# A change to a kernel

A Trainium2 kernel in Tile. Each change is traced through the code before it is run; then its result is given, and at the end why.

## The reference

~~~python
import jax, jax.numpy as jnp
from jax import lax
import numpy as np
D_MODEL = 1024
BATCH = 1
SEQ = 2048
DEPTH = 1
HEAD_DIM = 64
MIX_WIDTH = D_MODEL
FOX_HEADS = (MIX_WIDTH // 2) // HEAD_DIM
SWA_Q_HEADS = (MIX_WIDTH // 2) // HEAD_DIM
SWA_KV_HEADS = 2
SWA_GROUP = SWA_Q_HEADS // SWA_KV_HEADS
WINDOW = 128
Q_BLOCK = 128
ROPE_THETA = 10000.0
RMS_EPS = 1e-6
FOX_W = FOX_HEADS * HEAD_DIM
SWA_W = SWA_Q_HEADS * HEAD_DIM
SWA_KV_W = SWA_KV_HEADS * HEAD_DIM
IN_SIZES = (FOX_W, FOX_W, FOX_W, FOX_HEADS, FOX_W, SWA_W, SWA_KV_W, SWA_KV_W, SWA_W)
IN_WIDTH = FOX_W * 4 + FOX_HEADS + SWA_W * 2 + SWA_KV_W * 2
kernel_name = "hybrid_fox_swa_sink_parallel_heads"
def rms_norm(x, g):
    xf = x.astype(jnp.float32)
    y = xf * lax.rsqrt(jnp.mean(xf * xf, axis=-1, keepdims=True) + RMS_EPS)
    return (y * g.astype(jnp.float32)).astype(x.dtype)
def rope(x, positions):
    half = HEAD_DIM // 2
    inv_freq = ROPE_THETA ** (-jnp.arange(half, dtype=jnp.float32) / half)
    ang = positions.astype(jnp.float32)[..., None] * inv_freq
    cos = jnp.cos(ang)[:, :, None, :]
    sin = jnp.sin(ang)[:, :, None, :]
    xf = x.astype(jnp.float32)
    x1, x2 = xf[..., :half], xf[..., half:]
    return jnp.concatenate([x1 * cos - x2 * sin, x2 * cos + x1 * sin], axis=-1).astype(x.dtype)
def forgetting_attention(q, k, v, f_logit):
    B, S, H, d = q.shape
    nb = S // Q_BLOCK
    cum = jnp.cumsum(jax.nn.log_sigmoid(f_logit.astype(jnp.float32)), axis=1)
    cum = cum.transpose(0, 2, 1)
    kh = k.transpose(0, 2, 1, 3)
    vh = v.transpose(0, 2, 1, 3)
    q_blocks = q.transpose(0, 2, 1, 3).reshape(B, H, nb, Q_BLOCK, d).transpose(2, 0, 1, 3, 4)
    c_blocks = cum.reshape(B, H, nb, Q_BLOCK).transpose(2, 0, 1, 3)
    key_pos = jnp.arange(S)
    scale = d ** -0.5
    def one_block(args):
        qb, cb, n = args
        s = jnp.einsum('bhqd,bhkd->bhqk', qb, kh, preferred_element_type=jnp.float32) * scale
        s = s + cb[..., None] - cum[:, :, None, :]
        q_pos = n * Q_BLOCK + jnp.arange(Q_BLOCK)
        causal = key_pos[None, :] <= q_pos[:, None]
        s = jnp.where(causal, s, -jnp.inf)
        p = jax.nn.softmax(s, axis=-1)
        return jnp.einsum('bhqk,bhkd->bhqd', p.astype(vh.dtype), vh)
    out = lax.map(one_block, (q_blocks, c_blocks, jnp.arange(nb)))
    return out.transpose(1, 0, 3, 2, 4).reshape(B, S, H * d)
def sliding_window_sink_attention(q, k, v, sinks):
    B, S, _, d = q.shape
    nb = S // Q_BLOCK
    qb = q.reshape(B, nb, Q_BLOCK, SWA_KV_HEADS, SWA_GROUP, d)
    def with_prev(t):
        t = t.reshape(B, nb, Q_BLOCK, SWA_KV_HEADS, d)
        prev = jnp.pad(t[:, :-1], ((0, 0), (1, 0), (0, 0), (0, 0), (0, 0)))
        return jnp.concatenate([prev, t], axis=2)
    kk, vv = with_prev(k), with_prev(v)
    s = jnp.einsum('bnqhgd,bnshd->bnhgqs', qb, kk, preferred_element_type=jnp.float32) * (d ** -0.5)
    i = jnp.arange(Q_BLOCK)[:, None]
    j = jnp.arange(2 * Q_BLOCK)[None, :]
    rel = i + Q_BLOCK - j
    band = (rel >= 0) & (rel < WINDOW)
    valid_blk = (jnp.arange(nb)[:, None, None] > 0) | (j[None] >= Q_BLOCK)
    mask = band[None] & valid_blk
    s = jnp.where(mask[None, :, None, None], s, -jnp.inf)
    sink = jnp.broadcast_to(
        sinks.astype(jnp.float32).reshape(SWA_KV_HEADS, SWA_GROUP)[None, None, :, :, None, None],
        s.shape[:-1] + (1,))
    p = jax.nn.softmax(jnp.concatenate([s, sink], axis=-1), axis=-1)[..., :-1]
    out = jnp.einsum('bnhgqs,bnshd->bnqhgd', p.astype(vv.dtype), vv)
    return out.reshape(B, S, SWA_Q_HEADS * d)
def setup_inputs(seed: int = 0) -> dict:
    key = jax.random.key(seed)
    ks = jax.random.split(key, 12)
    x = jax.random.normal(ks[0], (BATCH, SEQ, D_MODEL), jnp.float32)
    c = jax.random.normal(ks[1], (BATCH, D_MODEL), jnp.float32)
    positions = jnp.broadcast_to(jnp.arange(SEQ, dtype=jnp.int32)[None, :], (BATCH, SEQ))
    w_ada = jax.random.normal(ks[2], (DEPTH, D_MODEL, 3 * D_MODEL), jnp.float32) * (0.5 * D_MODEL ** -0.5)
    b_ada = jax.random.normal(ks[3], (DEPTH, 3 * D_MODEL), jnp.float32) * 0.02
    g_pre = 1.0 + 0.1 * jax.random.normal(ks[4], (DEPTH, D_MODEL), jnp.float32)
    w_in = jax.random.normal(ks[5], (DEPTH, D_MODEL, IN_WIDTH), jnp.float32) * D_MODEL ** -0.5
    b_fgate = jax.random.uniform(ks[6], (DEPTH, FOX_HEADS), jnp.float32, 1.0, 4.0)
    sinks = jax.random.normal(ks[7], (DEPTH, SWA_Q_HEADS), jnp.float32)
    w_out = jax.random.normal(ks[8], (DEPTH, MIX_WIDTH, D_MODEL), jnp.float32) * MIX_WIDTH ** -0.5
    g_post = 1.0 + 0.1 * jax.random.normal(ks[9], (DEPTH, D_MODEL), jnp.float32)
    return {"x": x, "c": c, "positions": positions, "w_ada": w_ada, "b_ada": b_ada,
            "g_pre": g_pre, "w_in": w_in, "b_fgate": b_fgate, "sinks": sinks,
            "w_out": w_out, "g_post": g_post}
def reference(x, c, positions, w_ada, b_ada, g_pre, w_in, b_fgate, sinks, w_out, g_post):
    B, S, _ = x.shape
    split_points = [int(v) for v in np.cumsum(IN_SIZES)[:-1]]
    for l in range(DEPTH):
        mod = jax.nn.silu(c) @ w_ada[l] + b_ada[l]
        shift, scale, gate = jnp.split(mod, 3, axis=-1)
        h = rms_norm(x, g_pre[l]) * (1.0 + scale[:, None, :]) + shift[:, None, :]
        proj = h @ w_in[l]
        qa, ka, va, fa, za, qb, kb, vb, zb = jnp.split(proj, split_points, axis=-1)
        oa = forgetting_attention(
            qa.reshape(B, S, FOX_HEADS, HEAD_DIM),
            ka.reshape(B, S, FOX_HEADS, HEAD_DIM),
            va.reshape(B, S, FOX_HEADS, HEAD_DIM),
            fa + b_fgate[l])
        oa = oa * jax.nn.silu(za)
        qb = rope(qb.reshape(B, S, SWA_Q_HEADS, HEAD_DIM), positions)
        kb = rope(kb.reshape(B, S, SWA_KV_HEADS, HEAD_DIM), positions)
        ob = sliding_window_sink_attention(qb, kb, vb.reshape(B, S, SWA_KV_HEADS, HEAD_DIM), sinks[l])
        ob = ob * jax.nn.silu(zb)
        y = jnp.concatenate([oa, ob], axis=-1) @ w_out[l]
        x = x + gate[:, None, :] * rms_norm(y, g_post[l])
    return x
_drawn_inputs = setup_inputs
def setup_inputs(seed=0):
    import zlib
    import numpy as np
    out = dict(_drawn_inputs(seed))
    spreads = {}
    factors = {'sinks': 8.0}
    for name, (base, spread) in spreads.items():
        noise = np.random.default_rng([zlib.crc32(name.encode()), seed]).standard_normal(out[name].shape)
        drawn = base * np.exp(spread * noise) if base else spread * noise
        out[name] = __import__('jax').numpy.asarray(drawn.astype(out[name].dtype))
    for name, factor in factors.items():
        out[name] = (out[name] * factor).astype(out[name].dtype)
    return out
~~~

## The kernel

This version passes the check below. Parts that the changes do not touch are left out, as marked.

~~~python
import math
from contextlib import ExitStack
import concourse.bass as bass
import concourse.tile as tile
from concourse import mybir
from concourse.bass_isa import ReduceOp
from concourse.masks import make_identity
from concourse._compat import with_exitstack
F32 = mybir.dt.float32
F16 = mybir.dt.float16
BF16 = mybir.dt.bfloat16
I16 = mybir.dt.int16
# ... lines 13 to 16 left out
P = 128
S = 2048
D = 1024
KT = D // P
NB = S // P
CH = 512
NCH = S // CH
HALF = 1024
EPS = 1e-6
PS_SCALE = 2.0 ** -25
NEG = -1.0e30
# ... lines 28 to 32 left out
XM, XR, VW = 66, 69, 129
# ... lines 34 to 54 left out
):
    nc = tc.nc
    V, A, G, PE, SP = nc.vector, nc.scalar, nc.gpsimd, nc.tensor, nc.sync
# ... lines 58 to 66 left out
    const = ctx.enter_context(tc.tile_pool(name="const", bufs=1))
    small = ctx.enter_context(tc.tile_pool(name="small", bufs=4))
    o_d = [dram.tile([CH, D], F32, name="o_d0")] + [dram.tile([4, 2, P, D], F16, name=f"o_d{t}") for t in range(1, NCH)]
    z_d = dram.tile([KT, P, S], F32, name="z_d")
    mx_d = [dram.tile([P, 1], F32, name=f"mx_d{n}") for n in range(3)]
    def sm(n, tag):
        return small.tile([P, n], F32, tag=tag, name=tag)
    def pow2_floor(dst, src, bits_tag):
        t = sm(1, bits_tag)
        V.tensor_scalar(t[:], src, 1.0e-30, None, op0=ALU.max)
        V.tensor_scalar(dst.bitcast(I32), t[:].bitcast(I32), 0x7F800000, None, op0=ALU.bitwise_and)
    def rsqrt_mean(dst, ss, n, eng=None):
        for _ in rsqrt_parts(dst, ss, n, eng=eng):
            pass
    def rsqrt_parts(dst, ss, n, more=None, eng=None):
        W = eng or V
        v = sm(n, "rs_v")
        if more is None:
            V.tensor_scalar(v[:], ss, -0.5 / D, -0.5 * EPS, op0=ALU.mult, op1=ALU.add)
        else:
            V.scalar_tensor_tensor(v[:], ss, -0.5 / D, more, op0=ALU.mult, op1=ALU.add)
        y = sm(n, "rs_y")
        h = small.tile([P, n], I32, tag="rs_h", name="rs_h")
        V.tensor_scalar(h[:], v[:].bitcast(I32), 1, 0x3FFFFFFF, op0=ALU.logical_shift_right, op1=ALU.bitwise_and)
        V.tensor_scalar(y[:].bitcast(I32), h[:], -1, 0x5F3759DF - (1 << 22), op0=ALU.mult, op1=ALU.add)
        for it in range(3):
            yield
            t = sm(n, "rs_t")
            if n == 1:
                W.scalar_tensor_tensor(t[:], y[:], y[:], v[:], op0=ALU.mult, op1=ALU.mult)
            else:
                W.tensor_tensor(t[:], y[:], y[:], op=ALU.mult)
                W.tensor_tensor(t[:], t[:], v[:], op=ALU.mult)
            y2 = dst if it == 2 else sm(n, "rs_y")
            if eng is None:
                V.scalar_tensor_tensor(y2[:], t[:], 1.5, y[:], op0=ALU.add, op1=ALU.mult)
            else:
                W.tensor_scalar(t[:], t[:], 1.5, None, op0=ALU.add)
                W.tensor_tensor(y2[:], t[:], y[:], op=ALU.mult)
            y = y2
    def root_scale(dst, ss):
        h = small.tile([P, 1], I32, tag="rs_h", name="sc_h")
        V.tensor_scalar(h[:], ss.bitcast(I32), 1, None, op0=ALU.logical_shift_right)
# ... lines 110 to 118 left out
    def early_pool(name, bufs):
        return early.enter_context(tc.tile_pool(name=name, bufs=bufs, side="right", reuse_waits="tile"))
    xin, hst, vbw = early_pool("xin", 4), early_pool("hst", 3), early_pool("vbw", 1)
    trig = early_pool("trig", 1)
    swx = ExitStack()
    swc = swx.enter_context(tc.tile_pool(name="swc", bufs=1))
    hT = [(hpool if i < 2 else hlate).tile([P, 2, KT, CH], F16, name=f"hT{i}") for i in range(NCH)]
    cosT = swc.tile([P, S], F32, name="cosT")
    sinT = swc.tile([P, S], F32, name="sinT")
    pH = const.tile([P, 1], F32, name="pH")
# ... lines 129 to 137 stand in the diff
    dmask = const.tile([P, P], BF16, name="dmask")
    triu = const.tile([P, P], F32, name="triu")
    ones = const.tile([P, P], F32, name="ones")
    sil = const.tile([P, KT], F32, name="sil")
    kf = const.tile([P, 1], F32, name="kf")
    mxs = const.tile([P, 3], F32, name="mxs")
    bfg = const.tile([P, 8], F32, name="bfg")
    snk = const.tile([P, 8], F32, name="snk")
    fac8 = const.tile([P, KT], F32, name="fac8")
    wrt = const.tile([P, 1], F32, name="wrt")
    wsc = const.tile([P, KT], F32, name="wsc")
    ysc = const.tile([P, 1], F32, name="ysc")
    dgz = trig.tile([P, P], F32, name="dgz")
    def kappa(pw, name):
        kap = const.tile([P, 1], F32, name=f"kap_{name}")
# ... lines 153 to 178 left out
    def w_load(key, pieces, eng=None):
        raw = wpool.tile([P, KT, P], F32, tag="wraw", name=f"wr_{key}")
        o = 0
        for col0, n in pieces:
            (eng or G).dma_start(raw[:, :, o:o + n], w_in0[:, col0:col0 + n].rearrange("(k p) n -> p k n", p=P))
            o += n
        wq[key] = [raw]
    def w_load_kv():
        raw = vbw.tile([P, KT, P + VB], F32, tag="wraw", name="wr_kv")
        for o, col0, n in ((0, OFF_KB, 2 * P), (2 * P, OFF_FA, 8)):
            G.dma_start(raw[:, :, o:o + n], w_in0[:, col0:col0 + n].rearrange("(k p) n -> p k n", p=P))
        wq["kb"], wq["vb"] = [raw[:, :, 0:P]], [raw[:, :, P:]]
    def w_max(key):
        mx = sm(1, "w_mx")
# ... lines 193 to 195 left out
        G.dma_start(md[:], mx[:])
        wq[key].append(md)
    def w_back(key):
        mxr = mxp.tile([P, P], F32, tag="mxr", name="mxr")
        G.dma_start(mxr[:], wq[key].pop().rearrange("p o -> (p o)").partition_broadcast(P))
        wq[key].append(mxr)
    def w_scale(key):
# ... lines 203 to 206 left out
        else:
            mx2 = sm(1, "w_mx2")
            V.tensor_reduce(mx2[:], mxr[:], axis=AX.X, op=ALU.max)
        pw = sm(1, "w_pw")
# ... lines 211 to 213 left out
        sw = sm(1, "w_sw")
# ... lines 215 to 217 left out
    def w_high(key):
# ... lines 219 to 228 left out
        A.activation(whl[:, 0], raw[:], AF.Identity, scale=sw[:])
# ... lines 230 to 241 left out
    def o_store(on, pool, ci, rows_, cols_, eng, lag):
# ... lines 243 to 245 left out
        u0, u1 = rows_.start // P, rows_.stop // P
        oh = pool.tile([P, u1 - u0, 2, on.shape[-1]], F16, tag="oh", name="oh")
        def low():
            V.tensor_tensor(oh[:, :, 1], on, oh[:, :, 0], op=ALU.subtract)
            eng.dma_start(o_d[ci][u0:u1, :, :, cols_].rearrange("u n p c -> p (u n) c"),
                          oh[:].rearrange("p u n c -> p (u n) c"))
        after(lag, lambda: A.activation(oh[:, :, 0], on, AF.Copy))
# ... lines 253 to 256 left out
    def col(name):
        return const.tile([P, 1], F32, name=name)
    def w_done(key):
# ... lines 260 to 267 left out
        elif kind == "qb":
# ... lines 269 to 273 left out
            snd[key] = const.tile([P, 2], F32, name=f"snd_{key}")
            isc_ = sm(1, "w_sw")
# ... lines 276 to 289 left out
    def proj_units(key, ci, evac):
        st_ = {}
        def unit(k):
# ... lines 293 to 295 left out
            for n, (a, b) in enumerate(((0, 0), (0, 1), (1, 0))):
                PE.matmul(ps, whl[:, a, k, :], hT[ci][:, b, k, :],
# ... lines 298 to 301 left out
    def value_units(p, ci, vt):
        st_ = {}
        def unit(n_):
# ... lines 305 to 308 left out
            for k in range(2 * (n_ % 4), 2 * (n_ % 4) + 2):
                for n, (a, b) in enumerate(((0, 0), (1, 0), (0, 1))):
                    PE.matmul(ps[:, (u % 2) * 2 * P:(u % 2 + 1) * 2 * P], hT[ci][:, a, k, u * P:(u + 1) * P],
                              wv[p][:, b, k, :], start=(k == 0 and n == 0), stop=(k == KT - 1 and n == 2))
            if n_ % 8 == 7:
# ... lines 314 to 316 left out
                after(1, lambda: A.activation(hi, pv4, AF.Copy, scale=PS_SCALE))
# ... lines 318 to 324 left out
    def evac_z(kt, key, ci):
        def evac(ps, free):
            t = op_.tile([P, CH], F32, tag="tz", name="tz")
            def mul():
                V.scalar_tensor_tensor(t[:], t[:], 1.0, ps, op0=ALU.add, op1=ALU.mult)
                free()
                G.dma_start(z_d[kt, :, ci * CH:(ci + 1) * CH], t[:])
            after(1, lambda: A.activation(t[:], ps, AF.Tanh, scale=czs[key][:]))
# ... lines 333 to 335 left out
    def load_x(t):
        if t // 4 == 1:
            xt[t] = hT[3][:, (t % 4) // 2, 4 * (t % 2):4 * (t % 2) + 4, :].rearrange("p k n -> p (k n)").bitcast(F32)
        else:
            xt[t] = (xlate["pool"] if t >= 12 else xin).tile([P, D], F32, tag="xt", name=f"xt{t}")[:]
        SP.dma_start(xt[t], xs[t * P:(t + 1) * P, :])
    def squares(ci, us=range(4), eng=None):
        if ci not in rstd:
            rstd[ci] = sm(4, "ss"), sm(4, "rst")
        for u in us:
            junk = hst.tile([P, D], BF16, tag="junk", name="junk", bufs=1)
            x_, sum_ = xt[ci * 4 + u], rstd[ci][0][:, u:u + 1]
            if eng is None:
                A.activation(junk[:], x_, AF.Square, accum_out=sum_)
            else:
                eng.scalar_tensor_tensor(junk[:], x_, 1.0, x_, op0=ALU.mult, op1=ALU.mult, accum_out=sum_)
    def root(ci):
        ss, rst = rstd[ci]
        rsqrt_mean(rst, ss[:], 4, G if ci else None)
    def normal(ci, us=range(4)):
        for u in us:
            t, r = ci * 4 + u, rstd[ci][1][:, u:u + 1]
            if ci == 0:
                A.activation(xt[t], xt[t], AF.Copy, scale=r)
            else:
                V.tensor_scalar(xt[t], xt[t], r, None, op0=ALU.mult)
    def turn(ci, k, px=None):
        px = px or ps_x.tile([P, CH], F32, tag="x", name="px")
        for u in range(4):
            PE.transpose(px[:, u * P:(u + 1) * P], xt[ci * 4 + u][:, k * P:(k + 1) * P], ident[:])
        hf = hst.tile([P, CH], F32, tag="hf", name="hf")
        hi, lo = hT[ci][:, 0, k, :], hT[ci][:, 1, k, :]
        def scaled():
            for dst in ([hi] if k % 2 == 0 else []) + [hf[:]]:
                A.activation(dst, px[:], AF.Identity, scale=Gp[:, k:k + 1], bias=Shp[:, k:k + 1])
# ... lines 371 to 386 left out
    st = start.enter_context(tc.tile_pool(name="start", bufs=1, reuse_waits="tile"))
    wad = start.enter_context(tc.tile_pool(name="wad", bufs=8, reuse_waits="tile"))
    with tc.manual_schedule():
        rows = st.tile([32, P], F32, name="rows")
        rowc = st.tile([KT + 1, P], F32, name="rowc")
        posi = st.tile([4, CH], I32, name="posi")
        posf = st.tile([4, CH], F32, name="posf")
        sel = st.tile([4, 4, 32], F32, name="sel")
        V.memset(ones[:], 1.0)
        V.memset(lift[:], LIFT_A)
        SP.dma_start(rowc[0:KT], c[0].rearrange("(k p) -> k p", p=P))
        SP.dma_start(rowc[KT:KT + 1], inv_freq.rearrange("p o -> o p"))
        SP.dma_start(posi[:], positions[0].rearrange("(g n) -> g n", g=4))
        wa = {}
        def load_ada(half, k):
            wa[half, k] = wad.tile([P, D], F32, tag="wa", name=f"wa{half}{k}")
            SP.dma_start(wa[half, k][:], w_ada0[k * P:(k + 1) * P, half * D:(half + 1) * D])
        A.dma_start(rows[0:8], g_pre[0].rearrange("(k p) -> k p", p=P))
        A.dma_start(rows[8:32], b_ada[0].rearrange("(k p) -> k p", p=P))
        for k in range(KT):
            load_ada(1, k)
        for t in range(2):
            load_x(t)
        make_identity(nc, ident)
# ... lines 411 to 417 stand in the diff
        cols = st.tile([P, 32], F32, name="cols")
        V.tensor_copy(sel[:], ident[0:4, 0:4].unsqueeze(2).broadcast_to([4, 4, 32]))
        V.tensor_copy(colc[:], bk[0][:, 0:KT + 1])
        th = st.tile([P, KT], F32, name="th")
        A.activation(th[:], colc[:, 0:8], AF.Tanh, scale=0.5)
        hc = st.tile([P, KT], F32, name="hc")
# ... lines 424 to 426 left out
        PE.matmul(bk[1][:], sel[:].rearrange("g a b -> g (a b)"), posf[:], start=True, stop=True)
        silb = st.tile([P, KT, P], F32, name="silb")
        V.tensor_copy(silb[:], sil[:].unsqueeze(2).broadcast_to([P, KT, P]))
        pm = {1: [ps_x.tile([P, CH], F32, tag="x", name="pm") for _ in range(2)], 0: [bk[1], bk[2]]}
        acc = [wpool.tile([P, D], F32, tag="wraw", name="acc0"), st.tile([P, D], F32, name="acc1")]
        def ada_mm(half, lhsT, rows_, begin, end):
            for n in range(2):
                PE.matmul(pm[half][n][:], lhsT, rows_[:, n * CH:(n + 1) * CH], start=begin, stop=end)
# ... lines 435 to 437 left out
        PE.transpose(bk[2][:, 0:4 * KT], rows[:], ident[0:32, 0:32])
        def ada_dve(half, k, first_, parts=1):
            for n in range(parts):
                cc = slice(n * D // parts, (n + 1) * D // parts)
# ... lines 442 to 448 left out
        def ada_col(half, dst):
            for k in range(KT):
                V.scalar_tensor_tensor(acc[half][:, k * P:(k + 1) * P], pm[half][k // 4][:, (k % 4) * P:(k % 4 + 1) * P],
                                       1.0, ident[:], op0=ALU.mult, op1=ALU.mult, accum_out=dst[:, k:k + 1])
        zero = st.tile([P, P], F32, name="zero")
# ... lines 454 to 461 stand in the diff
        kl = st.tile([P, CH], F32, name="kl")
        V.tensor_scalar(ang[:], bk[1][:], colc[:, KT:KT + 1], None, op0=ALU.mult)
        MAGIC = 1.5 * 2.0 ** 23
        V.tensor_scalar(kl[:], ang[:], 1.0 / TWO_PI, MAGIC, op0=ALU.mult, op1=ALU.add)
        V.tensor_scalar(kl[:], kl[:], -MAGIC, None, op0=ALU.add)
# ... lines 467 to 470 left out
        for _ in range(3):
# ... lines 472 to 482 left out
        sn_ = trig.tile([P, CH], F32, name="sn_")
        cs_ = trig.tile([P, CH], F32, name="cs_")
        A.activation(sp_[:], ang[:], AF.Sin)
        V.scalar_tensor_tensor(kh[:], ang[:], -1.0, ang[:], op0=ALU.mult, op1=ALU.max)
        V.tensor_scalar(kh[:], kh[:], -1.0, math.pi / 2, op0=ALU.mult, op1=ALU.add)
# ... lines 488 to 494 stand in the diff
        for k in (1, 3, 5, 7):
            ada_pe(1, k)
        for k in (2, 4, 6):
            ada_dve(1, k, k == 2)
        for k in range(2):
# ... lines 500 to 508 left out
        mx3 = st.tile([P, 2], F32, name="mx3")
        for n, key in enumerate(first[:2]):
            V.tensor_reduce(mx3[:, n:n + 1], wq[key][0], axis=AX.XY, op=ALU.max, apply_absolute_value=True)
        PE.transpose(bk[0][0:2, 0:P], mx3[:], ident[:])
# ... lines 513 to 516 left out
        m3 = st.tile([2, 1], F32, name="m3")
        V.tensor_reduce(m3[:], bk[0][0:2, 0:P], axis=AX.X, op=ALU.max)
        dg3 = st.tile([2, 2], F32, name="dg3")
        V.tensor_scalar(dg3[:], ident[0:2, 0:2], m3[:], None, op0=ALU.mult)
        PE.matmul(bk[0][:, P:P + 2], ones[0:2, :], dg3[:], start=True, stop=True)
# ... lines 522 to 556 left out
        bmx = st.tile([P, 1], F32, name="bmx")
        V.tensor_reduce(bmx[:], bnd[:], axis=AX.X, op=ALU.max)
        dgb = st.tile([P, P], F32, name="dgb")
        V.tensor_scalar(dgb[:], ident[:], bmx[:], None, op0=ALU.mult)
        PE.matmul(bk[0][:, 0:P], ones[:], dgb[:], start=True, stop=True)
        turned += [turn(0, 4)] + [turn(0, k, bk[k - 4]) for k in (5, 6)]
        bm = st.tile([P, 1], F32, name="bm")
        V.tensor_reduce(bm[:], bk[0][:, 0:P], axis=AX.X, op=ALU.max)
        pow2_floor(pH[:], bm[:], "p2t")
        ipH = st.tile([P, 1], F32, name="ipH")
# ... lines 567 to 578 left out
        V.tensor_scalar(dgz[:], ident[:], mxs[:, 2:3], None, op0=ALU.mult)
# ... lines 580 to 588 left out
    def open_fox():
# ... lines 590 to 598 left out
        fx["cst"] = cst = fxv.tile([P, XR], F16, name="cst")
# ... lines 600 to 604 left out
    def const_turn():
        px = bk[bank()][:]
        PE.matmul(px[0:XR, 0:P], fx["cst"][:], identh[:], start=True, stop=True)
        after(1, lambda: A.activation(fx["crow"][64:XR, :], px[64:XR, 0:P], AF.Copy))
# ... lines 609 to 613 left out
        if (p, ci) not in va_made:
# ... lines 615 to 617 left out
    def swa_pool(name, bufs, **kw):
        return swa.enter_context(tc.tile_pool(name=name, bufs=bufs, reuse_waits="tile", **kw))
# ... lines 620 to 630 left out
    def evac_rope(ci, finish, pool):
        cols_ = slice(ci * CH, (ci + 1) * CH)
        def evac(ps, free):
            qf = swt.tile([P, CH], F32, tag="qf", name="qf")
            qs = swt.tile([P, CH], F32, tag="qs", name="qs")
            qc = op_.tile([P, CH], F32, tag="tz", name="qc")
            stg = (pool or abp).tile([P, 2, CH], F16, tag="st", name="stb")
            def copy():
                A.activation(qf[:], ps, AF.Copy, scale=PS_SCALE)
# ... lines 640 to 735 left out
    class Pair:
# ... lines 737 to 765 left out
            self.sm_ = sws.tile([P, 4, P + 1], F32, tag="ss", name="sm_")
# ... lines 767 to 769 left out
        def turn(self):
# ... lines 771 to 775 left out
                        stp.tile([P, 2, CH], F16, tag="st", name="ptb") for b in range(2)]
# ... lines 777 to 779 left out
            def split():
# ... lines 781 to 784 left out
                for n in range(2):
                    G.affine_select(ptt[0][:, n], fold[:, n], [[0, 4], [-1, P]], ALU.is_ge, 0.0,
                                    base=-1, channel_multiplier=1)
                    G.affine_select(ptt[1][:, n], fold[:, n], [[0, 4], [1, P]], ALU.is_ge, 0.0,
                                    base=0, channel_multiplier=-1)
            after(1, split)
        def pv(self):
            j, i = self.j, self.i
            po = ps_pv.tile([P, 4, 64], F32, tag="pv", name="pob")
            for e, (i_, k0, nk) in enumerate(self.blocks):
                for h in range(2):
                    for b in range(nk):
                        for n, (pp_, vv) in enumerate(((0, 0), (0, 1), (1, 0))):
                            PE.matmul(po[:, 2 * e + h, :], self.ptt[b + 2 - nk][:, pp_, 2 * e + h, :],
                                      vb[:, k0 + b, self.g, 64 * vv:64 * vv + 64],
                                      start=(b == 0 and n == 0), stop=(b == nk - 1 and n == 2))
            def out_():
                on = onp.tile([P, 2, P], F32, tag="on", name="on")
                V.tensor_tensor(on[:].rearrange("p e (h d) -> p (e h) d", h=2), po[:],
                                self.rinv[:].unsqueeze(2).broadcast_to([P, 4, 64]), op=ALU.mult)
                o_store(on[:], onp, i // 4, slice((i % 4) * P, (i % 4 + 2) * P), slice((4 + j) * P, (5 + j) * P), G, 1)
            after(1, out_)
# ... lines 807 to 853 left out
    for ci in range(NCH):
# ... lines 855 to 881 left out
    N_PRO = len(punits)
# ... lines 883 to 896 left out
    def evac_qk(hd, ci):
        cols_ = slice(ci * CH, (ci + 1) * CH)
        def evac(ps, free):
            T = Ts[hd % 2]
            stg = stp.tile([P, 2, CH], F16, tag="st", name="stq")
            def lo():
                V.scalar_tensor_tensor(stg[:, 1, :], ps, PS_SCALE, stg[:, 0, :], op0=ALU.mult, op1=ALU.subtract)
                free()
                SP.dma_start(T[0:64, 0:2, cols_], stg[0:64, 0, :].unsqueeze(1).broadcast_to([64, 2, CH]))
                SP.dma_start(T[64:128, 3, cols_], stg[64:128, 0, :])
                SP.dma_start(T[0:64, 2:4, cols_], stg[64:128, :, :])
                SP.dma_start(T[64:128, 1, cols_], stg[0:64, 1, :])
            after(1, lambda: A.activation(stg[:, 0, :], ps, AF.Copy, scale=PS_SCALE))
# ... lines 910 to 914 left out
        j, ci = hd // 2, 2 * (hd % 2) + n
        return proj_units(f"za{j}", ci, evac_z(j, f"za{j}", ci))
    for ci in range(NCH):
# ... lines 918 to 940 left out
    def fill(n, each=None):
        for _ in range(n):
# ... lines 943 to 954 left out
    with swa_order:
# ... lines 956 to 963 left out
        wss, wst = sm(16, "a_m"), sm(2, "wst")
        wsq = {}
        base = N_PRO
# ... lines 967 to 972 left out
        for n, wd in enumerate(windows):
            goal = base + (N_SWA - base) * (n + 1) // NW
# ... lines 975 to 987 left out
            if n > 1:
                windows[n - 2].pv()
# ... lines 990 to 994 left out
            if n:
                A.activation(wsq[n - 1][:], wsq[n - 1][:], AF.Square, accum_out=wss[:, (n - 1) % 16:(n - 1) % 16 + 1])
# ... lines 997 to 1005 left out
        windows[NW - 2].pv()
        tick()
        fill(6)
        windows[NW - 1].pv()
        tick()
        tick()
        A.activation(wsq[NW - 1][:], wsq[NW - 1][:], AF.Square, accum_out=wss[:, 15:16])
        V.tensor_reduce(wst[:, 1:2], wss[:], axis=AX.X, op=ALU.add)
        wsum = sm(1, "w_mx2")
# ... lines 1015 to 1018 left out
    def fox_pool(name, bufs, **kw):
        return fox.enter_context(tc.tile_pool(name=name, bufs=bufs, reuse_waits="tile", **kw))
# ... lines 1021 to 1026 left out
    op_ = foxl.enter_context(tc.tile_pool(name="opa", bufs=2, reuse_waits="tile"))
# ... lines 1028 to 1034 left out
    fxh = fxs.enter_context(tc.tile_pool(name="fxh", bufs=3, side="right", reuse_waits="tile"))
    gacc = gat.tile([P, D], F32, name="gacc")
    gw = {}
    def gate_load(k):
        gw[k] = gat.tile([P, D], F32, tag="gw", name=f"gw{k}")
        src = {KT: b_ada[0, 2 * D:3 * D].partition_broadcast(P), KT + 1: g_post[0].partition_broadcast(P)}
        G.dma_start(gw[k][:], src[k] if k in src else w_ada0[k * P:(k + 1) * P, 2 * D:3 * D])
    def gate_use(k):
        if k == 0:
            V.tensor_scalar(gacc[:], gw[k][:], sil[:, 0:1], None, op0=ALU.mult)
        elif k < KT:
            V.scalar_tensor_tensor(gacc[:], gw[k][:], sil[:, k:k + 1], gacc[:], op0=ALU.mult, op1=ALU.add)
        elif k == KT:
            for n in range(2):
                cc = slice(n * CH, (n + 1) * CH)
                pg = bk[bank()][:]
                PE.matmul(pg, ones[:], gacc[:, cc], start=True, stop=True)
                V.tensor_tensor(gw[k][:, cc], pg, gw[k][:, cc], op=ALU.add)
            V.tensor_copy(gacc[:], gw[k][:])
        else:
            V.tensor_tensor(gacc[:], gacc[:], gw[k][:], op=ALU.mult)
    def const_rows(n, eng):
        for slot, r0, r1 in ((0, 64, 66), (2, 66, 68), (0, 68, 69)):
            eng.dma_start(Ts[n][r0:r1, slot, :].rearrange("p (u q) -> p u q", q=P),
                          fx["crow"][r0:r1, :].unsqueeze(1).broadcast_to([r1 - r0, NB, P]))
    def ext_rows(cols, w, places):
        px = bk[bank()][:]
        PE.matmul(px[0:LW, 0:P], cols, identh[:], start=True, stop=True)
        rw = fxr.tile([48, P], F16, tag="rw", name="rw")
        def put():
            A.activation(rw[0:w, :], px[0:w, 0:P], AF.Copy)
# ... lines 1066 to 1069 left out
    Ts = [fxq.tile([P, 4, S], F16, name=f"T{n}") for n in range(2)]
    def key_limbs(hd):
        cv = sm(NB, "a_cv")
        V.tensor_scalar(cv[:], csum[:, hd, :], isc[f"qk{hd}"][:], None, op0=ALU.mult)
        for col, x_, nx in ((0, XA, True), (1, XB, True), (2, XC, False)):
            lc = lk[:, NB * col:NB * col + NB]
            V.tensor_scalar(lc, cv[:], 1.0 / x_, None, op0=ALU.mult)
            if nx:
                cv2 = sm(NB, "a_cv")
                V.scalar_tensor_tensor(cv2[:], lc, -x_, cv[:], op0=ALU.mult, op1=ALU.add)
                cv = cv2
    def key_rows(hd):
        T = Ts[hd % 2]
        ext_rows(lk[:], 3 * NB,
                 [(0, 2 * NB, T[64:66, 2, :]), (2 * NB, NB, T[68:69, 2, :])])
    mxt = {}
    def max_units(hd, ci):
        T = Ts[hd % 2]
        def seg(u, pc):
            if (u, pc) == (0, 0):
                mxt[hd, ci] = sm(16, "a_m")
# ... lines 1091 to 1094 left out
            PE.matmul(mx[:, :w], T[0:XM, 0, i * P:(i + 1) * P], T[0:XM, 2, pc * CH:pc * CH + w],
# ... lines 1096 to 1098 left out
            else:
                V.tensor_tensor_reduce(mx[:, :w], mx[:, :w], cmask[:, CH - w:], scale=1.0, scalar=2 * NEG,
                                       op0=ALU.add, op1=ALU.max, accum_out=m3[:, u, pc:pc + 1])
        def rows():
            m3 = mxt.pop((hd, ci))[:].rearrange("p (u c) -> p u c", u=4)
            if ci:
                m4 = sm(4, "a_m4")
# ... lines 1106 to 1111 left out
            mr = sm(4, "a_mr")
            V.scalar_tensor_tensor(mr[:], lq_[:, 0:4], XA, m4, op0=ALU.mult, op1=ALU.add)
            V.tensor_scalar(lq_[:, 4:8], mr[:], -1.0 / XB, None, op0=ALU.mult)
        def ext():
            ext_rows(lq[ci % 2][:], 8,
                     [(0, 8, T[66:68, 0, ci * CH:(ci + 1) * CH])])
# ... lines 1118 to 1120 left out
    class Step:
        def __init__(self, hd, ci, blocks, first, last):
            self.hd, self.ci, self.first, self.last = hd, ci, first, last
            self.blocks, o = [], 0
            for b in blocks:
                u0 = max(0, b - 4 * ci)
                self.blocks.append((b, u0, o))
                o += CH - u0 * P
            self.w = o
        def scores(self):
            T, ci = Ts[self.hd % 2], self.ci
            self.st = ps_st.tile([P, 2 * CH], F32, tag="st", name="sta")
            for b, u0, o in self.blocks:
# ... lines 1134 to 1144 stand in the diff
        def high(self):
            self.ph = fxh.tile([P, 2, 2 * CH], F16, tag="ph", name="pha")
# ... lines 1147 to 1152 stand in the diff
                self.po_[0] = ps_po.tile([P, 4, 65], F32, tag="po", name="poa")
            po = self.po_[0]
            for n, (b, u0, o) in enumerate(self.blocks):
                for u in range(u0, 4):
                    pq = slice(o + (u - u0) * P, o + (u - u0 + 1) * P)
                    PE.matmul(po[:, u, :], ph[:, 0, pq], vt[:, b, hd, 0:65],
                              start=(self.first and n == 0 and u == 0), stop=False)
                    PE.matmul(po[:, u, 0:64], ph[:, 0, pq], vt[:, b, hd, 65:VW], start=False, stop=False)
                    PE.matmul(po[:, u, :], ph[:, 1, pq], vt[:, b, hd, 0:65], start=False,
                              stop=(self.last and n == len(self.blocks) - 1))
            if self.last:
                rinv = sm(4, "a_ri")
                V.reciprocal(rinv[:], po[:, :, 64])
                on = op_.tile([P, 4, 64], F32, tag="ona", name="ona")
                V.tensor_tensor(on[:], po[:, :, 0:64], rinv[:].unsqueeze(2).broadcast_to([P, 4, 64]), op=ALU.mult)
                o_store(on[:], op_, self.ci, slice(0, CH), slice(hd * 64, (hd + 1) * 64), SP, 1 if hd == 7 else 2)
        po_ = {}
    steps = []
    for hd in range(8):
        for ci in range(NCH):
            bl = [[b, b + 1] for b in range(0, 4 * ci + 4, 2)]
            steps += [Step(hd, ci, b, n == 0, n == len(bl) - 1) for n, b in enumerate(bl)]
    NS = len(steps) // 8
    munits, ext = [], None
    for hd in range(8):
        for ci in range(NCH):
# ... lines 1179 to 1182 left out
    M_HEAD, M_LEAD, PV_LAG = 44, 34, 2
    def w_slot(n):
        return oio["w"][:, n // KT, n % KT, :]
    def open_out():
# ... lines 1187 to 1190 left out
        op_ = foxo.enter_context(tc.tile_pool(name="opo", bufs=2, reuse_waits="tile"))
        stp = Quarters(fx["wv"].tile([P, 2, KT, 2 * P], F16, tag="whl", name="sv"))
        oio["w"] = wo.tile([P, 2, KT, D], F16, name="wohl")
        fm = sm(1, "w_p2")
# ... lines 1195 to 1199 left out
    def w_out_load(m):
        k, cc = m % KT, slice((m // KT) * CH, (m // KT + 1) * CH)
        if m < KT:
            w_raw[m] = stp.tile([P, CH], F32, tag="st", name=f"wo{m}")
# ... lines 1204 to 1208 left out
    def w_out_split(m):
        k, cc = m % KT, slice((m // KT) * CH, (m // KT + 1) * CH)
        raw, hi = w_raw.pop(m), w_slot(k)[:, cc]
        A.activation(hi, raw[:], AF.Copy, scale=wsc[:, k:k + 1])
# ... lines 1213 to 1217 left out
        def tile(self, shape, dtype, **kw):
            v = self.flat[:, self.n * HALF:(self.n + 1) * HALF]
            self.n = (self.n + 1) % 4
            if dtype == F32:
                return v.bitcast(F32)
            if dtype == BF16:
                v = v.bitcast(BF16)
            return v.rearrange("p (a b) -> p a b", a=shape[1])
    class Out:
        def __init__(self, t):
            self.t = t
        def load(self):
# ... lines 1230 to 1232 left out
            T, n = Ts[n // 2], n % 2
            if T is Ts[0]:
                o, z = T[:, n, :], T[:, 2 + n, :]
            else:
                o, z = T[:, 2 * n, :], T[:, 2 * n + 1, :]
# ... lines 1238 to 1246 left out
        def turn(self, lag):
            if self.t < 4:
                px = [bk[bank()][:].rearrange("p (k n) -> p k n", k=4) for _ in range(2)]
                for k in range(KT):
                    PE.transpose(px[k // 4][:, k % 4, :], self.o[:, k * P:(k + 1) * P], ident[:])
            self.hl = wpool.tile([P, 2, KT, P], F16, tag=("whl", "wraw")[self.t % 2], name="oz")
            self.sc = sm(1, "w_pw")
            hi, lo = self.hl[:, 0], self.hl[:, 1]
            gs = sm(1, "w_mx")
# ... lines 1256 to 1265 left out
            def squares_():
                junk = stp.tile([P, KT, P], BF16, tag="st", name="zj")
                A.activation(junk[:], self.z, AF.Square, accum_out=gs[:])
            def scale_():
                pg = bk[bank()][:, 0:1]
                PE.matmul(pg, ones[:].bitcast(BF16).rearrange("p (n two) -> p two n", two=2)[:, 1], gs1,
                          start=True, stop=True)
                root_scale(self.sc[:], pg)
                self.inv = sm(1, "w_sw")
# ... lines 1275 to 1279 left out
            after(lag + 1, lambda: A.activation(hi, self.z, AF.Copy, scale=self.sc[:]))
            after(lag + 2, lambda: V.scalar_tensor_tensor(lo, self.z, self.sc[:], hi, op0=ALU.mult, op1=ALU.subtract))
        def last(self, k):
# ... lines 1283 to 1291 left out
            for k2 in range(2 * (k % 4), 2 * (k % 4) + 2):
                for m_, (i, j) in enumerate(((0, 0), (0, 1), (1, 0))):
                    PE.matmul(py, self.hl[:, i, k2, :], w_slot(8 * j + k2)[:, cc],
                              start=(k2 == 0 and m_ == 0), stop=(k2 == KT - 1 and m_ == 2))
            if k % 4 < 3:
                return
            def evac():
                junk = stp.tile([P, 2, CH], BF16, tag="st", name="yj")
                A.activation(junk[:, 0, 0:w], py, AF.Square, scale=self.inv[:], accum_out=self.ss[:, 1 + h:2 + h])
                V.scalar_tensor_tensor(self.y[:, cc], py, self.inv[:], gacc[:, cc], op0=ALU.mult, op1=ALU.mult)
                release(b)
                if h == 0:
                    self.more = sm(4, "a_ri")[:, 0:1]
                    V.tensor_tensor(self.more, self.ss[:, 0:1], self.ss[:, 1:2], op=ALU.add)
                    V.tensor_scalar(self.more, self.more, -0.5 / D, -0.5 * EPS, op0=ALU.mult, op1=ALU.add)
                else:
                    self.rst = sm(1, "y_rs")
                    for _ in rsqrt_parts(self.rst, self.ss[:, 2:3], 1, self.more):
                        pass
                    self.store()
            after(1, evac)
        def product(self, n, k):
            if n == 1 and self.t == NB - 1:
                return self.last(k)
            cc = slice(n * CH, (n + 1) * CH)
            if k == 0:
                self.b = bank(True)
                if n == 0:
                    self.ss = sm(3, "y_ss")
# ... lines 1321 to 1324 left out
            for m_, (i, j) in enumerate(((0, 0), (0, 1), (1, 0))):
                PE.matmul(py, self.hl[:, i, k, :], w_slot(8 * j + k)[:, cc],
# ... lines 1327 to 1329 left out
            def evac():
                if n == 0:
                    self.y = xy(2 + self.t % 2)
                junk = stp.tile([P, 2, CH], BF16, tag="st", name="yj")
                V.scalar_tensor_tensor(self.y[:, cc], py, self.inv[:], gacc[:, cc], op0=ALU.mult, op1=ALU.mult)
                A.activation(junk[:, 0, :], py, AF.Square, scale=self.inv[:], accum_out=self.ss[:, n:n + 1])
                release(b)
            after(1, evac)
            if n == 1:
                after(4, self.root)
                after(7, self.store)
        def root(self):
            ss = self.ss
            V.tensor_tensor(ss[:, 0:1], ss[:, 0:1], ss[:, 1:2], op=ALU.add)
            self.rst = sm(1, "y_rs")
            rsqrt_mean(self.rst, ss[:, 0:1], 1)
        def store(self):
            y, rst = self.y, self.rst
            parts = 2 if self.t == NB - 1 else 1
            for n in range(parts):
                cc = slice(n * D // parts, (n + 1) * D // parts)
                V.scalar_tensor_tensor(y[:, cc], y[:, cc], rst[:], self.x[:, cc], op0=ALU.mult, op1=ALU.add)
                SP.dma_start(os_[self.t * P:(self.t + 1) * P, cc], y[:, cc])
    outs = [Out(t) for t in range(NB)]
    ounits, oev, start_ = [], {}, {}
# ... lines 1355 to 1368 left out
    def ofill(n, each=None):
        for _ in range(n):
            for f in oev.pop(opos[0], []):
                f()
            ounits[opos[0]]()
            opos[0] += 1
            if each:
                each()
    with tc.manual_schedule():
# ... lines 1378 to 1381 left out
        const_rows(1, A)
# ... lines 1383 to 1385 left out
        PE.matmul(pw_, ones[:], wsum[:], start=True, stop=True)
# ... lines 1387 to 1402 left out
        for _ in range(3):
            tick()
        key_rows(1)
        steps[0].scores()
# ... lines 1407 to 1409 left out
        w_all = sum(s.w for s in steps[:7 * NS])
        w_acc = 0
        for s, stp_ in enumerate(steps):
# ... lines 1413 to 1418 left out
            if hd == 7 and r >= 8:
                npn, fil = N_IN * (r - 8) // (NS - 9) - opos[0], ofill
# ... lines 1421 to 1437 left out
            if s:
                steps[s - 1].low()
# ... lines 1440 to 1444 left out
            if s + 1 < len(steps):
                steps[s + 1].scores()
# ... lines 1447 to 1449 left out
            if s >= PV_LAG:
                steps[s - PV_LAG].pv()
# ... lines 1452 to 1465 left out
            if s == len(steps) - 2:
# ... lines 1467 to 1471 left out
                outs[r // 2 - 3].turn(3)
            if s % 8 == 0 and s // 8 < KT + 2:
                gate_load(s // 8)
            if s % 8 == 6 and s // 8 < KT + 2:
                gate_use(s // 8)
# ... lines 1477 to 1484 stand in the diff
        ozx = ExitStack()
        ozp = ozx.enter_context(tc.tile_pool(name="ozp", bufs=2, side="right", reuse_waits="tile"))
        ofill(len(ounits) - opos[0], tick2)
        for _ in range(4):
            tick()
# ... lines 1490 to 1495 left out
_OUTS = [((1, S, D), "float32")]
# ... lines 1497 to 1518 left out
~~~

## The check

Each version is built for the chip and then run in the instruction-level simulator with its race detector on. The run must end, and the outputs must be finite and agree with the reference within bounds. A version can fail by a data race, a semaphore race, a deadlock, NaN or inf, wrong values, a read of memory that it has not written, or a refusal by the build. The simulator fills memory that was never written with NaN and refuses most reads of bytes that still belong to an earlier tile. Tile gives a tile its slot at its first write; tiles of one tag take their slots in the order in which the code first writes them, while other ready work may be reordered; a deadlock over slots is found when the kernel is built.

## Change 1, to the kernel above

~~~diff
--- before.py
+++ after.py
@@ -129,9 +129,7 @@
     Gp = const.tile([P, KT], F32, name="Gp")
     Shp = const.tile([P, KT], F32, name="Shp")
     ident = const.tile([P, P], F32, name="ident")
-    identb = const.tile([P, P], BF16, name="identb")
     identh = const.tile([P, P], F16, name="identh")
-    dmaskT = const.tile([P, P], BF16, name="dmaskT")
     lift = const.tile([P, 1], F32, name="lift")
     pfl = const.tile([P, 1], F32, name="pfl")
     csum = const.tile([P, 8, NB], F32, name="csum")
@@ -411,7 +409,6 @@
         w_load_kv()
         G.dma_start(snk[:], sinks[0].partition_broadcast(P))
         G.dma_start(bfg[:], b_fgate[0].partition_broadcast(P))
-        V.tensor_copy(identb[:], ident[:])
         V.tensor_copy(identh[:], ident[:])
         PE.transpose(bk[0][:, 0:KT + 1], rowc[:], ident[0:KT + 1, 0:KT + 1])
         colc = st.tile([P, KT + 1], F32, name="colc")
@@ -454,8 +451,6 @@
         V.memset(zero[:], 0.0)
         dm32 = st.tile([P, P], F32, name="dm32")
         G.affine_select(dm32[:], zero[:], [[-1, P]], ALU.is_ge, NEG, base=0, channel_multiplier=1)
-        dm32t = st.tile([P, P], F32, name="dm32t")
-        G.affine_select(dm32t[:], zero[:], [[1, P]], ALU.is_ge, NEG, base=0, channel_multiplier=-1)
         G.affine_select(triu[:], ones[:], [[1, P]], ALU.is_ge, 0.0, base=0, channel_multiplier=-1)
         ang = st.tile([P, CH], F32, name="ang")
         kh = st.tile([P, CH], F32, name="kh")
@@ -488,7 +483,6 @@
         A.activation(cs_[:], kh[:], AF.Sin)
         A.activation(sn_[:], sp_[:], AF.Copy, scale=-1.0)
         A.activation(dmask[:], dm32[:], AF.Copy)
-        A.activation(dmaskT[:], dm32t[:], AF.Copy)
         V.tensor_copy(cols[:], bk[2][:, 0:4 * KT])
         def col8(name):
             return st.tile([P, KT], F32, name=name)
@@ -1134,11 +1128,8 @@
                 w = CH - u0 * P
                 kb_ = slice(b * P, (b + 1) * P)
                 qc = slice(ci * CH + u0 * P, (ci + 1) * CH)
-                diag = b >= 4 * ci
                 PE.matmul(self.st[:, o:o + w], T[:, 3, kb_], T[:, 1, qc], start=True, stop=False)
-                PE.matmul(self.st[:, o:o + w], T[0:XR, 2, kb_], T[0:XR, 0, qc], start=False, stop=not diag)
-                if diag:
-                    PE.matmul(self.st[:, o:o + P], identb[:], dmaskT[:], start=False, stop=True)
+                PE.matmul(self.st[:, o:o + w], T[0:XR, 2, kb_], T[0:XR, 0, qc], start=False, stop=True)
         def exp32(self):
             self.p32 = fxp.tile([P, 2 * CH], F32, tag="p32", name="p32")
             A.activation(self.p32[:, :self.w], self.st[:, :self.w], AF.Exp, scale=scl[f"qk{self.hd}"][:], bias=lift[:])
@@ -1147,6 +1138,10 @@
             A.activation(self.ph[:, 0, :self.w], self.p32[:, :self.w], AF.Copy)
         def low(self):
             V.tensor_tensor(self.ph[:, 1, :self.w], self.p32[:, :self.w], self.ph[:, 0, :self.w], op=ALU.subtract)
+            for b, u0, o in self.blocks:
+                if b >= 4 * self.ci:
+                    d = self.ph[:, :, o:o + P]
+                    G.affine_select(d, d, [[0, 2], [1, P]], ALU.is_ge, 0.0, base=0, channel_multiplier=-1)
         def pv(self):
             hd, ph = self.hd, self.ph
             if self.first:
@@ -1477,8 +1472,9 @@
         assert pos[0] == len(punits) and mi == len(munits) and opos[0] == N_IN and not events
         tick()
         steps[-1].low()
-        for n in range(PV_LAG, 0, -1):
-            steps[-n].pv()
+        steps[-2].pv()
+        ofill(4)
+        steps[-1].pv()
         tick()
         tick()
         fxs.close()
~~~

### Trace

1. Hunks in order.
- Constants: drops the const tiles `identb` (BF16) and `dmaskT` (BF16).
- Start: drops `V.tensor_copy(identb[:], ident[:])`.
- Masks: drops `dm32t` and its `G.affine_select`, then the `dmaskT` activation.
- `Step.scores`: drops the third matmul on diagonal blocks; the second now always has `stop=True`. Touches PSUM tag `st` of `ps_st`.
- `Step.low`: adds a GpSimd `affine_select` in place on `self.ph[:, :, o:o + P]` (F16, tag `ph`) for every diagonal block.
- Tail: `steps[-2].pv()`, `ofill(4)`, `steps[-1].pv()` in place of the two-trip loop.

2. Removed names. Are `identb`, `dmaskT` or `dm32t` still read? Among the printed lines the only readers were the removed copy, activation and matmul. `dmask` keeps `dm32`, which is still written before it. Lines 737 to 765, where the Pair scores are formed, are left out, so a reader there cannot be excluded; nothing printed shows one.

3. The accumulation group in `scores`. For step (ci=0, blocks [0,1]): b=0 has u0=0, o=0, w=512, filling one bank. b=1 has u0=1, o=512, w=384, in the second bank of the 1024-column F32 tile. For blocks [2,3]: b=2 has u0=2, o=0, w=256; b=3 has u0=3, o=256, w=128, both in bank 0. Matmuls run start, accumulate, start, accumulate. The second `start=True` clears the first group's written bits, but the first group is already complete and nothing adds to it again; its data stays. Removing the mask matmul leaves every column of `0:w` written. This closes on the order in the loop.

4. The select's geometry. `[[0, 2], [1, P]]`, `base=0`, `channel_multiplier=-1` gives value = column − partition. Partition is the key within block b (`T[:, 3, kb_]` is stationary), and column is the query from `u0 = b - 4*ci`, that is, query block b. Value ≥ 0 keeps query ≥ key, which is causal, and it matches the removed `dm32t` pattern. The 0 step covers both limbs. The slice `o:o+P` is query block u0, the one the old matmul masked. For ci=3, blocks [14,15]: o=0 and o=256, both inside w=384. Blocks such as [4,5] at ci=3 fail `b >= 12` and get no select. Geometry is right.

5. Operand legality and order. `ph` is SBUF F16, so GpSimd may touch it. Input and output are the same elements on the same partitions, so no Q7 core reads another's partitions. The chain is A writes `ph[:, 0]`, V writes `ph[:, 1]`, G rewrites both, and PE reads in `pv`. `steps[s - 1].low()` is issued before `steps[s - PV_LAG].pv()` with PV_LAG 2, so the select for step n is traced one trip before its `pv`. Tile orders these accesses by tile history. The tail calls `steps[-1].low()` before its `pv`. No race here.

6. Now the values between `scores` and the select. Formerly masked entries carried −1e30 into `Exp` and became 0. Now they carry the raw score. What bounds it? `exp32` computes exp of `st` with a scale and `bias=lift`. The row shift comes from `max_units`, whose diagonal segment uses `tensor_tensor_reduce(mx, mx, cmask[...], op0=add, op1=max)`. If `cmask` is the causal mask, as its name and its trailing slice suggest (its build is left out), the maximum covers only keys up to the query. Future keys are not bounded by it.

7. How far may a future key exceed the row maximum? The reference score is q·k/8 + cum[q] − cum[k], with cum a running sum of log-sigmoid, always decreasing. For k > q, cum[q] − cum[k] is positive and grows with k. The shape of the inputs: `b_fgate` uniform in 1 to 4; `fa` is h times a weight of variance 1/1024, h having rms near 1.1, so standard deviation near 1.1. At bias 1, mean −log_sigmoid is near 0.4; at 2.5, near 0.13; at 4, near 0.03. Over 127 steps inside one diagonal block these give about 50, 16 and 4. Eight heads drawn over 1 to 4 almost surely include several below 2, with sums of 25 or more. The q·k/8 part has a spread of order 1, and the causal maximum sits a few units above the diagonal entry. A row near the start of a block therefore sees unmasked exponents above 20, before `lift`.

8. Do those values fit? `p32` is F32 and holds e^40 comfortably, so `exp32` likely stays finite (overflow would need about 88). Then `high` does `A.activation(self.ph[:, 0, :self.w], self.p32[:, :self.w], AF.Copy)` into F16, whose largest finite value is 65504, about e^11.09. LIFT_A's value is left out; if it lifts probabilities, the margin above the maximum is even smaller, and a large negative lift would be needed to save it. With exponents of 20 to 50 the F16 write is inf.

9. Does the select erase it in time? `low` then computes `p32 - ph[:, 0]`, finite minus inf, giving −inf in the second limb. The later `affine_select` replaces both with 0.0, so if it selects and does not multiply, `pv` sees zeros and the output would be finite. But infinities have already been written into `ph` by two instructions. Could the F16 cast saturate instead? The Trainium skill does not say; an ordinary cast of a value over 65504 yields inf. If it did saturate, the low limb would still be p32 − 65504, far above 65504 for e^20, and the same limit applies to it. The check counts inf met on the way. It happens first in the first diagonal step of a head with a weak gate bias, long before the tail.

10. The tail. Before it, `opos[0] == N_IN`; `ofill(4)` runs four further units before `steps[-1].pv()` and before `ozp` is opened. The last `pv` at hd 7, ci 3 stores the last part of `o_d[3]`. The units after N_IN and their `oev` events are defined in left-out lines 1355 to 1368, so whether any of the four loads that part or needs `ozp` cannot be decided. The later `ofill(len(ounits) - opos[0], tick2)` recounts, so the total holds. `steps[-1].pv` uses `self.po_[0]`, allocated earlier in the same group, as the last step is not `first`. This is possible trouble only, and later.

11. Weighing. Select geometry, legality, group flags and ordering close on the printed lines. The range of unmasked future scores does not close: the shift covers causal keys only, while the forget-gate term lifts future keys by tens, past F16 in `high`. The tail is a lesser, undecided risk. The forecast is an infinity in `ph` at a diagonal block. The remaining doubt is whether an inf that the select later overwrites is counted.

Verdict before the run: it produces NaN or inf (chance of passing: 17 in 100).

### Result

The version produced NaN or inf.

~~~text
NonfiniteError: pha_7526 has 7281 nonfinite elements, 6.348528180803571%
~~~

## Trying a fix

Steps 6 to 8 found it: `pha` is the `ph` tile. Its 7281 nonfinite elements are 6.3485 % of 128 × 896, one limb of a diagonal step with `w` = 512 + 384, as `high` writes it. Future scores need bounding before `Exp`.

~~~diff
--- before.py
+++ after.py
@@ -1131,4 +1131,7 @@
                 PE.matmul(self.st[:, o:o + w], T[:, 3, kb_], T[:, 1, qc], start=True, stop=False)
                 PE.matmul(self.st[:, o:o + w], T[0:XR, 2, kb_], T[0:XR, 0, qc], start=False, stop=True)
+            for b, u0, o in self.blocks:
+                if b >= 4 * ci:
+                    V.tensor_tensor(self.st[:, o:o + P], self.st[:, o:o + P], triu[:], op=ALU.mult)
         def exp32(self):
             self.p32 = fxp.tile([P, 2 * CH], F32, tag="p32", name="p32")
~~~

`triu` holds 1 where the query is not before the key, else 0, so causal scores stay exact and future ones become 0. `Exp` then gives at most the lifted row maximum there, both limbs stay finite, and the select still zeroes them. VectorE has one PSUM input, and Tile orders it between the matmuls and `exp32`. The main remaining risk is `ofill(4)` without ticks, whose units are partly left out. Chance of passing: 77 in 100.

The patched version passed the check.

The run confirms that bounded future scores keep `ph` finite, and that `ofill(4)` is harmless beside them in the simulator; no hunk was tested alone, and the patched version was not run on a chip. The patch cures the fault. It keeps the change but gives part of it up: each diagonal block again pays an instruction before `Exp`. "At most the lifted row maximum" rests on a left-out row shift.

## Why change 1 failed

Here the run refused an infinity in an intermediate tile that `low` reads, even though a later instruction would overwrite it; the message names the tile. Before the change the −1e30 added in PSUM made future entries 0 in `Exp`, ahead of any F16 write. After it, `Exp` left some of them above 65504, where F16 ends by its number format, and `high` wrote them as infinities. Whether a chip's output would suffer is unclear: if the select replaces values, the infinities vanish before `pv`.

The trace in hindsight. The forecast was right. Step 8 decided it, after steps 6 and 7 found that future keys lose their bound.

Step 7 is false at "almost surely include several below 2": with eight biases uniform in 1 to 4, at least one is below 2 with chance about 0.96, at least two about 0.80, at least three about 0.53. One such head suffices.

Step 2 counts the removed copy among the readers, but that copy writes `identb`; its conclusion stands. The result settles step 11's doubt: the infinity in `ph`, which `low` reads before the select overwrites it, counts, as step 9 had said. It also shows no saturation in the simulator's cast. Step 6 rested on the left-out build of `cmask`, step 8 on the unseen `LIFT_A`. Step 10 left the tail undecided; the patched version keeps `ofill(4)` and passes.

To carry over. When a mask moves from before an exponential to after it, find how large the scores that the mask used to remove can be, and compare their exponentials with the largest finite value of every dtype written before the new mask.
